# A change to a kernel

A Trainium2 kernel in raw Bass. Each change is traced through the code before it is run; then its result is given, and at the end why.

## The inputs

From the reference program:

~~~python
D_MODEL = 1024
BATCH = 1
SEQ = 256
DEPTH = 2
N_HEADS = 8
N_KV_HEADS = 2
HEAD_DIM = 64
GQA_GROUP = N_HEADS // N_KV_HEADS
WINDOW = 128
ATTN_BLOCK = WINDOW
Q_DIM = N_HEADS * HEAD_DIM
KV_DIM = N_KV_HEADS * HEAD_DIM
N_BUCKETS = 32
MAX_DISTANCE = 128
POOL_WINDOWS = (2, 4, 8, 16)
POOL_GROUPS = 4
POOL_GROUP_DIM = 128
POOL_DIM = POOL_GROUPS * POOL_GROUP_DIM
GMLP_CHUNK = 128
GMLP_GROUPS = 4
GMLP_DIM = 512
GMLP_GROUP_DIM = GMLP_DIM // GMLP_GROUPS
N_BRANCHES = 3
GATE_DIM = N_BRANCHES * D_MODEL
SPLIT_POINTS = (Q_DIM, Q_DIM + KV_DIM, Q_DIM + 2 * KV_DIM, Q_DIM + 2 * KV_DIM + POOL_DIM, Q_DIM + 2 * KV_DIM + POOL_DIM + GMLP_DIM, Q_DIM + 2 * KV_DIM + POOL_DIM + 2 * GMLP_DIM)
IN_DIM = Q_DIM + 2 * KV_DIM + POOL_DIM + 2 * GMLP_DIM + GATE_DIM
PEER_HEADS = 8
N_KEYS = 128
N_EXPERTS = N_KEYS * N_KEYS
PEER_TOPK = 16
PEER_QDIM = 256
PEER_HALF = PEER_QDIM // 2
PEER_BLOCK = 128
EPS = 1e-6
NEG_INF = -1e30
kernel_name = "hybrid_gated_swa_pool_gmlp_peer"
def setup_inputs(seed: int = 0) -> dict:
    key = jax.random.key(seed)
    ks = jax.random.split(key, 24)
    f32 = jnp.float32
    L, D = DEPTH, D_MODEL
    def nrm(k, shape, scale):
        return jax.random.normal(k, shape, f32) * scale
    return {
        "x": nrm(ks[0], (BATCH, SEQ, D), 1.0),
        "rel_bias": nrm(ks[1], (N_BUCKETS, N_HEADS), 0.5),
        "final_gain": 1.0 + nrm(ks[2], (D,), 0.02),
        "attn_norm_gain": 1.0 + nrm(ks[3], (L, D), 0.02),
        "w_in": nrm(ks[4], (L, D, IN_DIM), D ** -0.5),
        "b_gate": nrm(ks[5], (L, GATE_DIM), 0.02),
        "attn_sinks": nrm(ks[6], (L, N_HEADS), 0.5),
        "w_pool": nrm(ks[7], (L, POOL_GROUPS, POOL_GROUP_DIM, POOL_GROUP_DIM), POOL_GROUP_DIM ** -0.5),
        "pool_scale": 1.0 + nrm(ks[8], (L, POOL_DIM), 0.02),
        "gmlp_v_gain": 1.0 + nrm(ks[9], (L, GMLP_DIM), 0.02),
        "w_spatial": nrm(ks[10], (L, GMLP_GROUPS, GMLP_CHUNK, GMLP_CHUNK), GMLP_CHUNK ** -0.5),
        "b_spatial": 1.0 + nrm(ks[11], (L, GMLP_GROUPS, GMLP_CHUNK), 0.02),
        "w_branch_a": nrm(ks[12], (L, Q_DIM, D), Q_DIM ** -0.5),
        "w_branch_b": nrm(ks[13], (L, POOL_DIM, D), POOL_DIM ** -0.5),
        "w_branch_c": nrm(ks[14], (L, GMLP_DIM, D), GMLP_DIM ** -0.5),
        "w_out": nrm(ks[15], (L, D, D), D ** -0.5),
        "ffn_norm_gain": 1.0 + nrm(ks[16], (L, D), 0.02),
        "peer_w_query": nrm(ks[17], (L, D, PEER_HEADS * PEER_QDIM), D ** -0.5),
        "peer_sub_keys1": nrm(ks[18], (L, N_KEYS, PEER_HALF), PEER_HALF ** -0.5),
        "peer_sub_keys2": nrm(ks[19], (L, N_KEYS, PEER_HALF), PEER_HALF ** -0.5),
        "peer_expert_u": nrm(ks[20], (L, N_EXPERTS, D), D ** -0.5),
        "peer_expert_v": nrm(ks[21], (L, N_EXPERTS, D), PEER_HEADS ** -0.5),
    }
def setup_inputs(seed=0):
    import zlib
    import numpy as np
    out = dict(_drawn_inputs(seed))
    spreads = {}
    factors = {'final_gain': 2.777,
     'b_gate': 2.976,
     'attn_sinks': 4.851,
     'gmlp_v_gain': 3.179,
     'b_spatial': 2.674}
    for name, (base, spread) in spreads.items():
        noise = np.random.default_rng([zlib.crc32(name.encode()), seed]).standard_normal(out[name].shape)
        drawn = base * np.exp(spread * noise) if base else spread * noise
        out[name] = __import__('jax').numpy.asarray(drawn.astype(out[name].dtype))
    for name, factor in factors.items():
        out[name] = (out[name] * factor).astype(out[name].dtype)
    return out
~~~

## The kernel

This version passes the check below. Parts that the changes do not touch are left out, as marked.

~~~python
from contextlib import ExitStack
import numpy as np
import concourse.bass as bass
from concourse import mybir
F32 = mybir.dt.float32
F32R = mybir.dt.float32r
U32 = mybir.dt.uint32
ALU = mybir.AluOpType
ACT = mybir.ActivationFunctionType
AX = mybir.AxisListType
P = 128
D = 1024
KD = D // P
S = 256
TT = S // P
DEPTH = 2
HEADS, HD = 8, 64
QC = HEADS * HD // P
WINDOW = 128
BUCKETS, MAX_DIST = 32, 128
GROUPS = 4
POOL_WINDOWS = (2, 4, 8, 16)
PAD = 16
BR = 3
PH, TOPK, NK = 8, 16, 128
HALF_N = 512
EPS = 1e-6
NEG = -1e30
LOW = -3e38
TILE = 1024
RING = 4
STEPS = 4
BODY = 32
T_PARAM = 0
T_Q = T_PARAM + 2
T_K = T_Q + QC
T_V = T_K + 1
T_PZ = T_V + 1
T_GU = T_PZ + GROUPS
T_GV = T_GU + GROUPS
T_MIX = T_GV + 4
MIX_HALF = BR * 6
T_WO = T_MIX + 2 * MIX_HALF
T_WQ = T_WO + 8
T_PU = T_WQ + 2 * PH
PARKED = 40
HELD = 16
EARLY = PARKED + HELD
T_HU = T_PU + PARKED
T_PV = T_HU + HELD
T_HV = T_PV + PARKED
T_MU = T_HV + HELD
NT = T_PU + 2 * NK
assert T_PU % RING == 0 and PARKED % RING == 0 and NK % RING == 0 and RING == 4
MAIN = NK - EARLY
PER = BODY // KD
HIS = NT - 2 - HELD
LOP = T_PV + MAIN
TERMS = ((0, 0), (0, 1), (1, 0))
C_SK = 0
C_WPOOL = C_SK + 2 * NK
C_WSP = C_WPOOL + GROUPS * P
C_AGAIN = C_WSP + GROUPS * P
C_FGAIN = C_AGAIN + KD
C_BGATE = C_FGAIN + KD
C_PSCALE = C_BGATE + BR * KD
C_VGAIN = C_PSCALE + GROUPS
C_SINK = C_VGAIN + GROUPS
C_BSP = C_SINK + HEADS
C_END = C_BSP + GROUPS * P
assert C_END <= 2 * TILE
K_ID = 0
K_IOTA = K_ID + P
K_CINV = K_IOTA + P
K_TRIL = K_CINV + GROUPS * S
K_OH = K_TRIL + P
NDIST = 2 * P + P - 1
K_END = K_OH + NDIST
PLAN = (
# ... lines 80 to 85 left out
NG = len(PLAN)
NBANK = 8
NGV = sum(who == "V" for _, who in PLAN)
NGA = NG - NGV
NCHAIN = 59
NSCAL = 14
def taken_before(group):
    return (sum(who == "V" for _, who in PLAN[:group]), sum(who == "A" for _, who in PLAN[:group]))
def bank_of(group):
    late = first("h2T")
    return group % NBANK if group < late else 4 + (group - late) % 4
def last_in_bank(group):
    if group >= first("h2T"):
        return group - 4 if group - 4 >= first("h2T") else None
    return group - NBANK if group >= NBANK else None
def first(name):
    return [n for n, _ in PLAN].index(name)
def program(nc, x_in, stream, consts_in, rel_in, fgain_in, out):
    ctx = ExitStack()
    with ctx:
        def sb(name, shape, dt=F32):
            return ctx.enter_context(nc.sbuf_tensor(name, shape, dt))
        def sem(name):
            return ctx.enter_context(nc.semaphore(name))
# ... lines 110 to 118 left out
        coef = sb("coef", [P, 2, 2, S], F32R)
        assert nc.sbuf_base == coef_base + 4 * 2 * 2 * S
        ids = sb("ids", [P, 2 * P])
        stat = sb("stat", [P, 16])
        used = [0]
        def part(*shape, dt=F32, at=None):
            n = int(np.prod(shape))
            a = used[0] if at is None else at
            if at is None:
                used[0] += n
            v = area[:, a:a + n]
            if dt != F32:
                v = v.bitcast(dt)
            if len(shape) == 1:
                return v
            names = [f"a{i}" for i in range(len(shape))]
            return v.rearrange(f"p ({' '.join(names)}) -> p {' '.join(names)}", **dict(zip(names[1:], shape[1:])))
        def halves_part(name, *shape):
            a = used[0]
            used[0] = a + 2 * int(np.prod(shape))
            return nc.alloc_sbuf_tensor_at(name, [P, 2, *shape], F32R, offset=area_base + 4 * a)
        gates_t = area[:, :].rearrange("p (e t) -> p e t", t=S)
# ... lines 141 to 172 left out
        used[0] = 2 * TILE
        qqT = part(PH, 2, S)
        used[0] = max(used[0], PARKED * S)
# ... lines 176 to 187 left out
        sel = part(3, TT, P)
        used[0] = max(used[0], used_mix)
        assert used[0] <= S * NK, used[0]
        x_row = x[:, :, :].rearrange("p t d -> p (t d)")
        selT = x_row[:, 0:3 * S].rearrange("p (c t) -> p c t", c=3)
        onehot1 = x_row[:, 3 * S:7 * S].rearrange("p (s u k) -> p s u k", s=STEPS, u=2)
        onehot2 = nc.alloc_sbuf_tensor_at("onehot2", [P, STEPS, 2, NK], F32, offset=coef_base)
        bank = [ctx.enter_context(nc.psum_tensor(f"bank{i}", [P, HALF_N], F32)) for i in range(NBANK)]
        acc = bank[0:4]
        bank_g = bank[4:6]
        bank_u = bank[6:8]
# ... lines 199 to 202 left out
        scratch = nc.dram_tensor("rel_scratch", (HEADS, P, NDIST), F32).ap()
        held = nc.dram_tensor("held_blocks", (HELD, P, S), F32).ap()
        ident = ids[:, K_ID:K_ID + P]
# ... lines 206 to 208 left out
        loaded = [sem(f"loaded{i}") for i in range(RING)]
        tiles_used = sem("tiles_used")
# ... lines 211 to 221 left out
        lo_pool = sem("lo_pool")
        lo_vector = sem("lo_vector")
# ... lines 224 to 231 left out
        groups_done = sem("groups_done")
        taken_v = sem("taken_v")
        taken_a = sem("taken_a")
# ... lines 235 to 245 left out
        sel_ready = sem("sel_ready")
# ... lines 247 to 249 left out
        outer_done = sem("outer_done")
        table_ready = sem("table_ready")
        act_done = sem("act_done")
        parked_ready = sem("parked_ready")
        hi_pool = sem("hi_pool")
        held_stored = [sem(f"held_stored{i}") for i in range(2)]
        held_loaded = [sem(f"held_loaded{i}") for i in range(2)]
        product_ready = sem("product_ready")
        coef_hi = sem("coef_hi")
        coef_ready = sem("coef_ready")
# ... lines 260 to 263 left out
        NQ = S // 2
        NG4 = S // 4
        block = ctx.enter_context(nc.Block())
        @block.sync
        def _(sp):
# ... lines 269 to 271 left out
            sp.dma_start(relx[0:BUCKETS, :], rel_in).then_inc(rel_loaded, 16)
            def load(n, s, l):
                sp.dma_start(ring[:, s, :], stream[bass.ds(l * NT + n, 1)].rearrange("a p c -> (a p) c"))\
                    .then_inc(loaded[s], 16)
            for k in range(2):
                sp.sem_inc(held_stored[k], 16)
            with sp.Fori(0, DEPTH) as l:
                sp.wait_ge(lo_pool, l * LOP + 1)
                sp.wait_ge(lo_vector, l * NK + 1)
                for s in range(RING):
                    load(s, s, l)
                sp.wait_ge(params_ready, l + 1)
                sp.dma_start(maps, consts_in[:, K_CINV:K_OH]).then_inc(maps_loaded, 16)
                sp.wait_ge(rel_written, 16)
                sp.dma_start(bias, bass.AP(scratch.tensor, P - 1, [[NDIST - 1, P], [P * NDIST, HEADS], [1, 2 * P]]))\
                    .then_inc(bias_loaded, 16)
                with sp.Fori(1, T_HU // RING + 1) as r:
                    for s in range(RING):
                        sp.wait_ge(lo_pool, l * LOP + r * RING + (s - RING + 2))
                        load(r * RING + s, s, l)
                with sp.Fori(0, HELD // RING) as r:
                    for s in range(RING):
                        sp.wait_ge(act_done, l * NK + r * RING + (PARKED + s + 1))
                        sp.dma_start(held[bass.ds(r * RING + s, 1)].rearrange("a p t -> (a p) t"), act[:, s % 2, :])\
                            .then_inc(held_stored[s % 2], 16)
                        sp.wait_ge(lo_pool, l * LOP + r * RING + (T_HU + s + 2))
                        load(r * RING + (T_HU + RING + s), s, l)
                for k in range(2):
                    sp.wait_ge(held_stored[k], l * (16 * HELD // 2) + 16 * (HELD // 2 + 1))
                def reload(h, k):
                    sp.dma_start(act[:, k, :], held[bass.ds(h, 1)].rearrange("a p t -> (a p) t")).then_inc(held_loaded[k], 16)
                for k in range(2):
                    reload(k, k)
                with sp.Fori(0, PARKED // RING) as r:
                    for s in range(RING):
                        sp.wait_ge(lo_vector, l * NK + r * RING + (s + 2))
                        load(r * RING + (T_PV + RING + s), s, l)
                def load_held(r, s, more):
                    sp.wait_ge(lo_vector, l * NK + r * RING + (PARKED + s + 2))
                    load(r * RING + (T_HV + RING + s), s, l)
                    if more:
                        sp.wait_ge(coef_ready, l * NK + r * RING + (PARKED + s + 1))
                        reload(r * RING + (s + 2), s % 2)
                with sp.Fori(0, HELD // RING - 1) as r:
                    for s in range(RING):
                        load_held(r, s, True)
                for s in range(RING):
                    load_held(HELD // RING - 1, s, s < 2)
                for s in range(RING):
                    if s in (0, 1, 3):
                        sp.wait_ge(lo_pool, l * LOP + (T_PV + 1 + (1, 2, 0, 3)[s]))
                    else:
                        sp.wait_ge(lo_vector, l * NK + (EARLY + 2))
                    load(T_MU + RING + s, s, l)
                with sp.Fori(2, 2 * MAIN // RING) as r:
                    for s in range(RING):
                        if s % 2:
                            sp.wait_ge(lo_pool, l * LOP + r * 2 + (T_PV + 1 + (s - 1) // 2))
                        else:
                            sp.wait_ge(lo_vector, l * NK + r * 2 + (EARLY - 1 + s // 2))
                        load(r * RING + (T_MU + s), s, l)
            sp.wait_ge(x_ready, 4 * DEPTH + 4)
# ... lines 334 to 339 left out
        def _(pool):
            pool.memset(relx[BUCKETS:BUCKETS + 1, :], NEG).then_inc(rel_low, 1)
            pool.wait_ge(rel_low, 1)
            pool.wait_ge(rel_vector, 1)
            pool.dma_start(scratch, relv.unsqueeze(1).to_broadcast([HEADS, P, NDIST])).then_inc(rel_written, 16)
            pool.wait_ge(consts_loaded, 16)
            pool.sem_inc(lo_pool, 1)
            def subtract(s):
                pool.tensor_tensor(halves[:, s, 1, :], ring[:, s, :], halves[:, s, 0, :].bitcast(F32), ALU.subtract)\
                    .then_inc(lo_pool, 1)
            def low(n, s, l, before=0):
                pool.wait_ge(hi_done, l * HIS + n - (before + 1))
                subtract(s)
            with pool.Fori(0, DEPTH) as l:
                pool.wait_ge(params_ready, l + 1)
                pool.sem_inc(lo_pool, 2)
                low(2, 2, l)
                low(3, 3, l)
                pool.wait_ge(maps_loaded, l * 16 + 16)
                for g in range(GROUPS):
                    i = pool.tensor_tensor(wsp[:, g, :], par[:, C_WSP + g * P:C_WSP + (g + 1) * P], tril, ALU.mult)
                i.then_inc(wsp_ready, 1)
                with pool.Fori(1, T_HU // RING) as r:
                    for s in range(RING):
                        low(r * RING + s, s, l)
                with pool.Fori(0, HELD // RING) as r:
                    for s in range(RING):
                        n = r * RING + (T_HU + s)
                        pool.wait_ge(tiles_used, l * NT + n - (RING - 1))
                        pool.wait_ge(loaded[s], l * (16 * NT // RING) + (n - s) * (16 // RING) + 16)
                        pool.tensor_tensor(halves[:, s, 0, :], ring[:, s, :], stat[:, 12:13].to_broadcast([P, TILE]),
                                           ALU.mult).then_inc(hi_pool, 1)
                        pool.wait_ge(hi_pool, l * HELD + r * RING + (s + 1))
                        subtract(s)
                low(T_MU, 0, l, HELD)
                with pool.Fori(0, (MAIN - 1) // 2) as r:
                    low(r * 4 + (T_MU + 1), 1, l, HELD)
                    low(r * 4 + (T_MU + 3), 3, l, HELD)
                low(NT - 3, 1, l, HELD)
        @block.scalar
        def _(a):
# ... lines 381 to 383 left out
                def squares(i):
                    wait(i)
                    hf, t = divmod(i, TT)
                    h = slice(hf * HALF_N, (hf + 1) * HALF_N)
                    a.activation(hn[:, t, h], x[:, t, h], ACT.Square, accum_out=stat[:, 6 * hf + t:6 * hf + t + 1])\
                        .then_inc(scal, 1)
# ... lines 390 to 401 left out
            with a.Fori(0, DEPTH) as l:
                g = [0]
                next_tile = [2]
                def high(n, s):
                    a.wait_ge(loaded[s], l * (16 * NT // RING) + (n - s) * (16 // RING) + 16)
                    a.activation(halves[:, s, 0, :], ring[:, s, :], ACT.Copy).then_inc(hi_done, 1)
                def high_up_to(last):
                    while next_tile[0] <= last:
                        n = next_tile[0]
                        if n >= RING:
                            a.wait_ge(tiles_used, l * NT + (n - RING + 1))
                        high(n, n % RING)
                        next_tile[0] += 1
                def group(name):
                    while PLAN[g[0]][1] != "A":
                        g[0] += 1
                    assert PLAN[g[0]][0] == name, (PLAN[g[0]], name)
                    a.wait_ge(groups_done, l * NG + (g[0] + 1))
                    g[0] += 1
                    return bank[bank_of(g[0] - 1)]
                def high_rows(name):
                    for c in range(4):
                        n, t = divmod(c, TT)
                        a.wait_ge(taken_v, l * NGV + taken_before(first(name) + c + 1)[0])
                        a.activation(hT[:, 0, 4 * n:4 * n + 4, t * P:(t + 1) * P], turned[:, c], ACT.Copy)\
                            .then_inc(hi_rows, 1)
# ... lines 428 to 495 left out
                for h in range(PH):
                    high_up_to(T_WQ + 2 * h + 1 + 3)
                    b = group("qq")
                    a.activation(qqT[:, h], b[:, :].rearrange("p (c t) -> p c t", c=2), ACT.Copy).then_inc(taken_a, 1)
                for n in range(8):
                    b = group("score")
                    a.activation(row[:, n // 4, 2 * (n % 4):2 * (n % 4) + 2].rearrange("p h c k -> p (h c k)"),
                                 b[:, :], ACT.Copy).then_inc(taken_a, 1)
                def gelu(o, s):
                    a.activation(o, bank_u[s][:, 0:S], ACT.Gelu_apprx_tanh).then_inc(act_done, 1)
                high_up_to(T_PU + RING - 1)
                a.activation(stat[:, 13:14], one, ACT.Gelu_apprx_tanh)
                def park(b, s):
                    gelu(gates_t[:, bass.ds(b, 1), :].rearrange("p e t -> p (e t)"), s % 2)
                with a.Fori(0, PARKED // RING - 1) as r:
                    for s in range(RING):
                        a.wait_ge(tiles_used, l * NT + r * RING + (T_PU + s + 1))
                        high(r * RING + (T_PU + RING + s), s)
                        park(r * RING + s, s)
                for s in range(RING):
                    a.wait_ge(tiles_used, l * NT + (T_HU - RING + s + 1))
                    park(PARKED - RING + s, s)
                a.wait_ge(shifted_ready, l + 1)
                a.activation(sel[:, 2], sel[:, 2], ACT.Exp).then_inc(gexp_ready, 1)
                for t in range(TT):
                    b = group("sel")
                    a.activation(selT[:, :, t * P:(t + 1) * P], b[:, 0:3 * P].rearrange("p (c t) -> p c t", c=3),
                                 ACT.Copy).then_inc(taken_a, 1)
                a.wait_ge(taken_a, l * NGA + NGA)
                a.activation(stat[:, 13:14], one, ACT.Gelu_apprx_tanh)
                with a.Fori(0, NQ // BODY) as j:
                    def square(q):
                        if q >= STEPS:
                            a.wait_ge(outer_done, l * NQ + j * BODY + (q - STEPS + 1))
                        a.activation(onehot1[:, q % STEPS, 1, :], iota, ACT.Square,
                                     bias=selT[:, 0, bass.ds(j * (2 * BODY) + (2 * q + 1), 1)], scale=-1.0)\
                            .then_inc(square_done, 1)
                    def onehot(q):
                        a.wait_ge(square_done, l * NQ + j * BODY + (q + 1))
                        rows = onehot1[:, q % STEPS, 1, :]
                        a.activation(rows, rows, ACT.Relu, bias=one, scale=-4.0).then_inc(onehot_ready, 1)
                    def table(g4):
                        a.wait_ge(outer_done, l * NQ + j * BODY + 2 * (g4 + 1))
                        a.activation(gates_t[:, PARKED:, bass.ds(j * (2 * BODY) + 4 * g4, 4)],
                                     bank_g[g4 % 2][:, :].rearrange("p (t e) -> p e t", t=4)[:, PARKED:, :], ACT.Copy)\
                            .then_inc(table_ready, 1)
                    def hold(i):
                        a.wait_ge(tiles_used, l * NT + j * PER + (T_HU + i + 1))
                        a.wait_ge(held_stored[i % 2], l * (16 * HELD // 2) + j * (16 * PER // 2) + 16 * (i // 2 + 1))
                        gelu(act[:, i % 2, :], i % 2)
# ... lines 546 to 560 left out
                with a.Fori(0, EARLY // RING) as r:
                    for s in range(RING):
                        a.wait_ge(tiles_used, l * NT + r * RING + (T_PV + s + 1))
                        high(r * RING + (T_PV + RING + s), s)
                def main(p, s, block=None, last=False):
                    a.wait_ge(tiles_used, l * NT + p + (T_MU + 1))
                    if not last:
                        high(p + (T_MU + RING), s)
                    if block is not None:
                        k = 1 if s == 1 else 0
                        a.wait_ge(coef_ready, l * NK + block - 1)
                        gelu(act[:, k, :], k)
                main(0, 0, EARLY)
# ... lines 574 to 585 left out
        def _(v):
# ... lines 587 to 593 left out
            with v.Fori(0, DEPTH) as l:
                links = [1]
                def link(ins):
                    links[0] += 1
                    ins.then_inc(chain, 1)
                    v.wait_ge(chain, l * NCHAIN + links[0])
                g = [0]
                def group(name):
                    while PLAN[g[0]][1] != "V":
                        g[0] += 1
                    assert PLAN[g[0]][0] == name, (PLAN[g[0]], name)
                    v.wait_ge(groups_done, l * NG + (g[0] + 1))
                    g[0] += 1
                    return bank[bank_of(g[0] - 1)]
                def halve(halves, full):
                    link(v.tensor_copy(halves[0], full))
                    return v.tensor_tensor(halves[1], full, halves[0].bitcast(F32), ALU.subtract)
# ... lines 611 to 623 left out
                def rstd(n, at, to):
                    v.wait_ge(root_ready, l * 3 + n)
                    v.reciprocal(stat[:, to:to + 2], stat[:, at:at + 2]).then_inc(rstd_ready, 1)
                    v.wait_ge(rstd_ready, l * 3 + n)
                def diagonals():
                    for t in range(TT):
                        i = v.tensor_scalar(diag[:, t, :], ident, stat[:, 4 + t:5 + t], None, ALU.mult)
                    i.then_inc(diag_ready, 1)
# ... lines 632 to 726 left out
                def then_search(ins):
                    links[0] += 1
                    ins.then_inc(chain, 1)
                    v.wait_ge(chain, l * NCHAIN + links[0])
                    v.memset(stat[:, 14:15], 0.0)
# ... lines 732 to 786 left out
                for t in range(TT):
                    i = v.tensor_tensor(gate[:, t], gate[:, t], gs[:, t].unsqueeze(2).to_broadcast([P, PH, TOPK]), ALU.mult)
                i.then_inc(sel_ready, 1)
                with v.Fori(0, NQ // BODY) as j:
                    v.wait_ge(taken_a, l * NGA + NGA)
                    v.wait_ge(act_done, l * NK + PARKED)
                    def onehots(q):
                        s = q % STEPS
                        if q >= STEPS:
                            v.wait_ge(outer_done, l * NQ + j * BODY + (q - STEPS + 1))
                        for u in range(2):
                            key1, key2, weight = (selT[:, c, bass.ds(j * (2 * BODY) + (2 * q + u), 1)] for c in range(3))
                            if u == 0:
                                v.tensor_scalar(onehot1[:, s, 0, :], iota, key1, None, ALU.is_equal)
                            i = v.tensor_scalar(onehot2[:, s, u, :], iota, key2, weight, ALU.is_equal, ALU.mult)
                        i.then_inc(onehots_ready, 1)
                    def gate_parked(g4):
                        v.wait_ge(table_ready, l * NG4 + j * (BODY // 2) + (g4 + 1))
                        place = gates_t[:, 0:PARKED, bass.ds(j * (2 * BODY) + 4 * g4, 4)]
                        v.tensor_tensor(place, bank_g[g4 % 2][:, :].rearrange("p (t e) -> p e t", t=4)[:, 0:PARKED, :],
                                        place, ALU.mult).then_inc(parked_ready, 1)
                    for q in range(BODY):
                        onehots(q)
                        if q % 2 == 0 and q >= 4:
                            gate_parked(q // 2 - 2)
                    gate_parked(BODY // 2 - 2)
                    gate_parked(BODY // 2 - 1)
                def low(b, n, s):
                    v.wait_ge(hi_done, l * HIS + n - (HELD + 1))
                    v.tensor_tensor(halves[:, s, 1, :], ring[:, s, :], halves[:, s, 0, :].bitcast(F32), ALU.subtract)\
                        .then_inc(lo_vector, 1)
                def parked(b, k, s, reuse):
                    low(b, b + T_PV, s)
                    if reuse:
                        v.wait_ge(tiles_used, l * NT + b + (T_PV - 1))
                    full = gates_t[:, bass.ds(b, 1), :].rearrange("p e t -> p (e t)")
                    v.tensor_copy(coef[:, k, 0, :], full).then_inc(coef_hi, 1)
                    v.wait_ge(coef_hi, l * NK + b + 1)
                    v.tensor_tensor(coef[:, k, 1, :], full, coef[:, k, 0, :].bitcast(F32), ALU.subtract)\
                        .then_inc(coef_ready, 1)
                v.wait_ge(parked_ready, l * NG4 + NG4)
                for b in range(RING):
                    parked(b, b % 2, b % RING, b >= 2)
                with v.Fori(1, PARKED // RING) as r:
                    for s in range(RING):
                        parked(r * RING + s, s % 2, s, True)
                def gated(b, k, n, s, used_at, held=False):
                    low(b, n, s)
                    if held:
                        v.wait_ge(held_loaded[k], l * (16 * HELD // 2) + (b - (PARKED + k)) * (16 // 2) + 16)
                    else:
                        v.wait_ge(act_done, l * NK + b + 1)
                    full = act[:, k, :]
                    v.tensor_tensor(full, full, gates_t[:, bass.ds(b, 1), :].rearrange("p e t -> p (e t)"),
                                    ALU.mult).then_inc(product_ready, 1)
                    v.wait_ge(product_ready, l * (NK - PARKED) + b - (PARKED - 1))
                    v.wait_ge(tiles_used, l * NT + used_at)
                    v.tensor_copy(coef[:, k, 0, :], full).then_inc(coef_hi, 1)
                    v.wait_ge(coef_hi, l * NK + b + 1)
                    v.tensor_tensor(coef[:, k, 1, :], full, coef[:, k, 0, :].bitcast(F32), ALU.subtract)\
                        .then_inc(coef_ready, 1)
                with v.Fori(0, HELD // RING) as r:
                    for s in range(RING):
                        b = r * RING + (PARKED + s)
# ... lines 851 to 857 left out
                gated(NK - 1, 1, NT - 1, 3, NT - 3)
                v.wait_ge(tiles_used, l * NT + NT)
                for hf in range(2):
                    for t in range(TT):
# ... lines 862 to 864 left out
            v.wait_ge(root_ready, 3 * DEPTH + 1)
            v.reciprocal(stat[:, 4:6], stat[:, 2:4]).then_inc(rstd_ready, 1)
            v.wait_ge(fgain_loaded, 16)
            v.wait_ge(rstd_ready, 3 * DEPTH + 1)
# ... lines 869 to 872 left out
        def _(pe):
            pe.wait_ge(consts_loaded, 16)
            pe.wait_ge(rel_loaded, 32)
            pe.wait_ge(rel_low, 1)
            pe.matmul(bank[0][0:HEADS, 0:NDIST], relx, oh, start=True, stop=True).then_inc(rel_product, 1)
            pe.wait_ge(rel_vector, 1)
            with pe.Fori(0, DEPTH) as l:
                g = [0]
                def group(name):
                    assert PLAN[g[0]][0] == name, (PLAN[g[0]], name)
                    prev = last_in_bank(g[0])
                    if prev is not None:
                        tv, ta = taken_before(prev + 1)
                        if PLAN[prev][1] == "V":
                            pe.wait_ge(taken_v, l * NGV + tv)
                        else:
                            pe.wait_ge(taken_a, l * NGA + ta)
                    g[0] += 1
                    return bank[bank_of(g[0] - 1)]
                def tile(n, k):
                    pe.wait_ge(lo_pool, l * LOP + n + 2)
                    return halves[:, n % RING].rearrange("p h (k c) -> p h k c", k=k)
                def product(o, stationary, moving, begin=True, end=True):
                    for n, (a, b) in enumerate(TERMS):
                        i = pe.matmul(o, stationary[a], moving[b], start=begin and n == 0, stop=end and n == len(TERMS) - 1)
                        first_of = i if n == 0 else first_of
                    return first_of, i
                def columns(n, o, second=None):
                    w = tile(n, KD)
                    for k in range(KD):
                        if second is not None and k == KD // 2:
                            pe.wait_ge(scaled, second)
                        one, i = product(o, (w[:, 0, k], w[:, 1, k]), (hT[:, 0, k], hT[:, 1, k]), k == 0, k == KD - 1)
                        if k == 0:
                            one.then_inc(tiles_used, 1)
                    return i
                def transpose_rows(name):
                    for n in range(2):
                        for t in range(TT):
                            b = group(name)
                            for k in range(4):
                                i = pe.matmul(b[:, k * P:(k + 1) * P], x[:, t, (4 * n + k) * P:(4 * n + k + 1) * P],
                                              diag[:, t, :], start=True, stop=True)
                            i.then_inc(groups_done, 1)
# ... lines 917 to 1065 left out
                def u_product(s, k, opens=False, chunks=range(KD)):
                    w = halves[:, s].rearrange("p h (k c) -> p h k c", k=KD)
                    for c in chunks:
                        one, i = product(bank_u[k][:, 0:S], (w[:, 0, c], w[:, 1, c]), (hT[:, 0, c], hT[:, 1, c]), c == 0,
                                         c == KD - 1)
                        if opens and c == 0:
                            one.then_inc(tiles_used, 1)
                    if chunks[-1] == KD - 1:
                        i.then_inc(tiles_used, 1)
                def v_product(b, s, k):
                    pe.wait_ge(lo_vector, l * NK + b + 2)
                    pe.wait_ge(coef_ready, l * NK + b + 1)
                    for t in range(TT):
                        for a, e in TERMS:
                            for hf in range(2):
                                i = pe.matmul(acc[2 * t + hf][:, :], coef[:, k, a, t * P:(t + 1) * P],
                                              halves[:, s, e, hf * HALF_N:(hf + 1) * HALF_N], start=False, stop=True,
                                              skip_group_check=True)
                    i.then_inc(tiles_used, 1)
                pe.wait_ge(taken_a, l * NGA + NGA - 2)
                for s in range(RING):
                    pe.wait_ge(lo_pool, l * LOP + (T_PU + s + 2))
                    if s >= 2:
                        pe.wait_ge(act_done, l * NK + (s - 1))
                    u_product(s, s % 2, opens=s == 0)
                with pe.Fori(1, PARKED // RING) as r:
                    for s in range(RING):
                        pe.wait_ge(lo_pool, l * LOP + r * RING + (T_PU + s + 2))
                        pe.wait_ge(act_done, l * NK + r * RING + (s - 1))
                        u_product(s, s % 2)
                pe.wait_ge(sel_ready, l + 1)
                for t in range(TT):
                    b = group("sel")
                    for c in range(3):
                        i = pe.transpose(b[:, c * P:(c + 1) * P], sel[:, c, t, :], ident)
                    i.then_inc(groups_done, 1)
                assert g[0] == NG
                with pe.Fori(0, NQ // BODY) as j:
                    for q in range(BODY):
                        s, g4 = q % STEPS, q // 2
                        pe.wait_ge(onehots_ready, l * NQ + j * BODY + (q + 1))
                        pe.wait_ge(onehot_ready, l * NQ + j * BODY + (q + 1))
                        if q % 2 == 0 and g4 >= 2:
                            pe.wait_ge(parked_ready, l * NG4 + j * (BODY // 2) + (g4 - 1))
                        for u in range(2):
                            o = (2 * q + u) % 4 * NK
                            i = pe.matmul(bank_g[g4 % 2][:, o:o + NK], onehot1[:, s, u, :], onehot2[:, s, u, :],
                                          start=True, stop=True)
                        i.then_inc(outer_done, 1)
                        if q % 2 == 0:
                            continue
                        block_of, c = q // KD, q % KD - 1
                        if c == 0:
                            pe.wait_ge(lo_pool, l * LOP + j * PER + (T_HU + block_of + 2))
                            pe.wait_ge(act_done, l * NK + j * PER + (PARKED + block_of - 1))
                        u_product(block_of, block_of % 2, chunks=[c, c + 1])
                with pe.Fori(0, EARLY // RING) as r:
                    for s in range(RING):
                        v_product(r * RING + s, s, s % 2)
                def u_main(b, s, k):
                    pe.wait_ge(lo_pool, l * LOP + b + (T_PV - EARLY + 2))
                    pe.wait_ge(act_done, l * NK + b - 1)
                    u_product(s, k)
# ... lines 1129 to 1160 left out
    def cols(w, c0, n):
        return w[:, c0:c0 + n * P].reshape(KD, P, n, P).transpose(2, 1, 0, 3).reshape(n, P, TILE)
# ... lines 1163 to 1203 left out
def kernel(**inputs):
# ... lines 1205 to 1215 left out
    args = [nc.dram_tensor(f"in_{n}", a.shape, mybir.dt.from_np(a.dtype), kind="ExternalInput").ap()
            for n, a in arrays.items()]
    out = nc.dram_tensor("out_y", (1, S, D), F32, kind="ExternalOutput").ap()
# ... lines 1219 to 1222 left out
~~~

## The check

Each version is built for the chip and then run in the instruction-level simulator with its race detector on. The run must end, and the outputs must be finite and agree with the reference within bounds. A version can fail by a data race, a semaphore race, a deadlock, NaN or inf, wrong values, a read of memory that it has not written, or a refusal by the build. The simulator fills memory that was never written with NaN and refuses most reads of bytes that still belong to an earlier tile.

## Change 1, to the kernel above

~~~diff
--- before.py
+++ after.py
@@ -172,7 +172,6 @@
         used_mix = used[0]
         used[0] = 2 * TILE
         qqT = part(PH, 2, S)
-        used[0] = max(used[0], PARKED * S)
         row = part(TT, PH, 2, NK)
         val = part(TT, PH, 2, TOPK)
         idx = part(TT, PH, 2, TOPK, dt=U32)
@@ -201,7 +200,7 @@
         relv = act_row[0:HEADS, HEADS:HEADS + NDIST]
         oh = area[0:BUCKETS + 1, S * NK - NDIST:S * NK]
         scratch = nc.dram_tensor("rel_scratch", (HEADS, P, NDIST), F32).ap()
-        held = nc.dram_tensor("held_blocks", (HELD, P, S), F32).ap()
+        held = nc.dram_tensor("held_blocks", (EARLY, P, S), F32).ap()
         ident = ids[:, K_ID:K_ID + P]
         iota = ids[:, K_IOTA:K_IOTA + P]
         cinv = maps[:, 0:GROUPS * S].rearrange("p (g t) -> p g t", g=GROUPS)
@@ -250,7 +249,6 @@
         outer_done = sem("outer_done")
         table_ready = sem("table_ready")
         act_done = sem("act_done")
-        parked_ready = sem("parked_ready")
         hi_pool = sem("hi_pool")
         held_stored = [sem(f"held_stored{i}") for i in range(2)]
         held_loaded = [sem(f"held_loaded{i}") for i in range(2)]
@@ -282,41 +280,50 @@
                     load(s, s, l)
                 sp.wait_ge(params_ready, l + 1)
                 sp.dma_start(maps, consts_in[:, K_CINV:K_OH]).then_inc(maps_loaded, 16)
+                for s in range(RING):
+                    sp.wait_ge(lo_pool, l * LOP + (s + 2))
+                    load(RING + s, s, l)
                 sp.wait_ge(rel_written, 16)
                 sp.dma_start(bias, bass.AP(scratch.tensor, P - 1, [[NDIST - 1, P], [P * NDIST, HEADS], [1, 2 * P]]))\
                     .then_inc(bias_loaded, 16)
-                with sp.Fori(1, T_HU // RING + 1) as r:
+                with sp.Fori(2, T_PU // RING + 1) as r:
                     for s in range(RING):
                         sp.wait_ge(lo_pool, l * LOP + r * RING + (s - RING + 2))
                         load(r * RING + s, s, l)
-                with sp.Fori(0, HELD // RING) as r:
+                def store(b, k):
+                    sp.wait_ge(act_done, l * NK + b + 1)
+                    sp.dma_start(held[bass.ds(b, 1)].rearrange("a p t -> (a p) t"), act[:, k, :])\
+                        .then_inc(held_stored[k], 16)
+                def load_behind(r, s):
+                    sp.wait_ge(lo_pool, l * LOP + r * RING + (T_PU + s + 2))
+                    load(r * RING + (T_PU + RING + s), s, l)
+                for s in range(RING):
+                    load_behind(0, s)
+                    if s >= 2:
+                        store(s - 2, s % 2)
+                with sp.Fori(1, EARLY // RING) as r:
                     for s in range(RING):
-                        sp.wait_ge(act_done, l * NK + r * RING + (PARKED + s + 1))
-                        sp.dma_start(held[bass.ds(r * RING + s, 1)].rearrange("a p t -> (a p) t"), act[:, s % 2, :])\
-                            .then_inc(held_stored[s % 2], 16)
-                        sp.wait_ge(lo_pool, l * LOP + r * RING + (T_HU + s + 2))
-                        load(r * RING + (T_HU + RING + s), s, l)
+                        load_behind(r, s)
+                        store(r * RING + (s - 2), s % 2)
                 for k in range(2):
-                    sp.wait_ge(held_stored[k], l * (16 * HELD // 2) + 16 * (HELD // 2 + 1))
-                def reload(h, k):
-                    sp.dma_start(act[:, k, :], held[bass.ds(h, 1)].rearrange("a p t -> (a p) t")).then_inc(held_loaded[k], 16)
+                    store(EARLY - 2 + k, k)
+                for k in range(2):
+                    sp.wait_ge(held_stored[k], l * (8 * EARLY) + 16 * (EARLY // 2 + 1))
+                def reload(b, k):
+                    sp.dma_start(act[:, k, :], held[bass.ds(b, 1)].rearrange("a p t -> (a p) t")).then_inc(held_loaded[k], 16)
                 for k in range(2):
                     reload(k, k)
-                with sp.Fori(0, PARKED // RING) as r:
+                def load_v(r, s, more):
+                    sp.wait_ge(lo_vector, l * NK + r * RING + (s + 2))
+                    load(r * RING + (T_PV + RING + s), s, l)
+                    if more:
+                        sp.wait_ge(coef_ready, l * NK + r * RING + (s + 1))
+                        reload(r * RING + (s + 2), s % 2)
+                with sp.Fori(0, EARLY // RING - 1) as r:
                     for s in range(RING):
-                        sp.wait_ge(lo_vector, l * NK + r * RING + (s + 2))
-                        load(r * RING + (T_PV + RING + s), s, l)
-                def load_held(r, s, more):
-                    sp.wait_ge(lo_vector, l * NK + r * RING + (PARKED + s + 2))
-                    load(r * RING + (T_HV + RING + s), s, l)
-                    if more:
-                        sp.wait_ge(coef_ready, l * NK + r * RING + (PARKED + s + 1))
-                        reload(r * RING + (s + 2), s % 2)
-                with sp.Fori(0, HELD // RING - 1) as r:
-                    for s in range(RING):
-                        load_held(r, s, True)
+                        load_v(r, s, True)
                 for s in range(RING):
-                    load_held(HELD // RING - 1, s, s < 2)
+                    load_v(EARLY // RING - 1, s, s < 2)
                 for s in range(RING):
                     if s in (0, 1, 3):
                         sp.wait_ge(lo_pool, l * LOP + (T_PV + 1 + (1, 2, 0, 3)[s]))
@@ -340,10 +347,11 @@
         def _(pool):
             pool.memset(relx[BUCKETS:BUCKETS + 1, :], NEG).then_inc(rel_low, 1)
             pool.wait_ge(rel_low, 1)
+            pool.sem_inc(lo_pool, 1)
             pool.wait_ge(rel_vector, 1)
+            pool.wait_ge(loaded[RING - 1], 16)
             pool.dma_start(scratch, relv.unsqueeze(1).to_broadcast([HEADS, P, NDIST])).then_inc(rel_written, 16)
             pool.wait_ge(consts_loaded, 16)
-            pool.sem_inc(lo_pool, 1)
             def subtract(s):
                 pool.tensor_tensor(halves[:, s, 1, :], ring[:, s, :], halves[:, s, 0, :].bitcast(F32), ALU.subtract)\
                     .then_inc(lo_pool, 1)
@@ -501,28 +509,29 @@
                     b = group("score")
                     a.activation(row[:, n // 4, 2 * (n % 4):2 * (n % 4) + 2].rearrange("p h c k -> p (h c k)"),
                                  b[:, :], ACT.Copy).then_inc(taken_a, 1)
-                def gelu(o, s):
-                    a.activation(o, bank_u[s][:, 0:S], ACT.Gelu_apprx_tanh).then_inc(act_done, 1)
+                def gelu(k):
+                    a.activation(act[:, k, :], bank_u[k][:, 0:S], ACT.Gelu_apprx_tanh).then_inc(act_done, 1)
+                def park(r, s):
+                    a.wait_ge(tiles_used, l * NT + r * RING + (T_PU + s + 1))
+                    a.wait_ge(held_stored[s % 2], l * (8 * EARLY) + r * (8 * RING) + 16 * (s // 2 + 1))
+                    gelu(s % 2)
                 high_up_to(T_PU + RING - 1)
                 a.activation(stat[:, 13:14], one, ACT.Gelu_apprx_tanh)
-                def park(b, s):
-                    gelu(gates_t[:, bass.ds(b, 1), :].rearrange("p e t -> p (e t)"), s % 2)
                 with a.Fori(0, PARKED // RING - 1) as r:
                     for s in range(RING):
                         a.wait_ge(tiles_used, l * NT + r * RING + (T_PU + s + 1))
                         high(r * RING + (T_PU + RING + s), s)
-                        park(r * RING + s, s)
-                for s in range(RING):
-                    a.wait_ge(tiles_used, l * NT + (T_HU - RING + s + 1))
-                    park(PARKED - RING + s, s)
+                        park(r, s)
                 a.wait_ge(shifted_ready, l + 1)
                 a.activation(sel[:, 2], sel[:, 2], ACT.Exp).then_inc(gexp_ready, 1)
-                for t in range(TT):
-                    b = group("sel")
-                    a.activation(selT[:, :, t * P:(t + 1) * P], b[:, 0:3 * P].rearrange("p (c t) -> p c t", c=3),
-                                 ACT.Copy).then_inc(taken_a, 1)
+                for s in range(RING):
+                    if s == RING - 1:
+                        for t in range(TT):
+                            b = group("sel")
+                            a.activation(selT[:, :, t * P:(t + 1) * P], b[:, 0:3 * P].rearrange("p (c t) -> p c t", c=3),
+                                         ACT.Copy).then_inc(taken_a, 1)
+                    park(PARKED // RING - 1, s)
                 a.wait_ge(taken_a, l * NGA + NGA)
-                a.activation(stat[:, 13:14], one, ACT.Gelu_apprx_tanh)
                 with a.Fori(0, NQ // BODY) as j:
                     def square(q):
                         if q >= STEPS:
@@ -536,13 +545,13 @@
                         a.activation(rows, rows, ACT.Relu, bias=one, scale=-4.0).then_inc(onehot_ready, 1)
                     def table(g4):
                         a.wait_ge(outer_done, l * NQ + j * BODY + 2 * (g4 + 1))
-                        a.activation(gates_t[:, PARKED:, bass.ds(j * (2 * BODY) + 4 * g4, 4)],
-                                     bank_g[g4 % 2][:, :].rearrange("p (t e) -> p e t", t=4)[:, PARKED:, :], ACT.Copy)\
+                        a.activation(gates_t[:, :, bass.ds(j * (2 * BODY) + 4 * g4, 4)],
+                                     bank_g[g4 % 2][:, :].rearrange("p (t e) -> p e t", t=4), ACT.Copy)\
                             .then_inc(table_ready, 1)
                     def hold(i):
                         a.wait_ge(tiles_used, l * NT + j * PER + (T_HU + i + 1))
-                        a.wait_ge(held_stored[i % 2], l * (16 * HELD // 2) + j * (16 * PER // 2) + 16 * (i // 2 + 1))
-                        gelu(act[:, i % 2, :], i % 2)
+                        a.wait_ge(held_stored[i % 2], l * (8 * EARLY) + j * (8 * PER) + (8 * PARKED + 16 * (i // 2 + 1)))
+                        gelu(i % 2)
                     for q in range(BODY):
                         if q % 2 == 0 and q >= 4:
                             table(q // 2 - 2)
@@ -569,7 +578,7 @@
                     if block is not None:
                         k = 1 if s == 1 else 0
                         a.wait_ge(coef_ready, l * NK + block - 1)
-                        gelu(act[:, k, :], k)
+                        gelu(k)
                 main(0, 0, EARLY)
                 with a.Fori(0, MAIN // 2 - 2) as r:
                     main(r * 4 + 1, 1, r * 2 + (EARLY + 1))
@@ -789,7 +798,6 @@
                 i.then_inc(sel_ready, 1)
                 with v.Fori(0, NQ // BODY) as j:
                     v.wait_ge(taken_a, l * NGA + NGA)
-                    v.wait_ge(act_done, l * NK + PARKED)
                     def onehots(q):
                         s = q % STEPS
                         if q >= STEPS:
@@ -800,54 +808,31 @@
                                 v.tensor_scalar(onehot1[:, s, 0, :], iota, key1, None, ALU.is_equal)
                             i = v.tensor_scalar(onehot2[:, s, u, :], iota, key2, weight, ALU.is_equal, ALU.mult)
                         i.then_inc(onehots_ready, 1)
-                    def gate_parked(g4):
-                        v.wait_ge(table_ready, l * NG4 + j * (BODY // 2) + (g4 + 1))
-                        place = gates_t[:, 0:PARKED, bass.ds(j * (2 * BODY) + 4 * g4, 4)]
-                        v.tensor_tensor(place, bank_g[g4 % 2][:, :].rearrange("p (t e) -> p e t", t=4)[:, 0:PARKED, :],
-                                        place, ALU.mult).then_inc(parked_ready, 1)
                     for q in range(BODY):
                         onehots(q)
-                        if q % 2 == 0 and q >= 4:
-                            gate_parked(q // 2 - 2)
-                    gate_parked(BODY // 2 - 2)
-                    gate_parked(BODY // 2 - 1)
                 def low(b, n, s):
                     v.wait_ge(hi_done, l * HIS + n - (HELD + 1))
                     v.tensor_tensor(halves[:, s, 1, :], ring[:, s, :], halves[:, s, 0, :].bitcast(F32), ALU.subtract)\
                         .then_inc(lo_vector, 1)
-                def parked(b, k, s, reuse):
-                    low(b, b + T_PV, s)
-                    if reuse:
-                        v.wait_ge(tiles_used, l * NT + b + (T_PV - 1))
-                    full = gates_t[:, bass.ds(b, 1), :].rearrange("p e t -> p (e t)")
-                    v.tensor_copy(coef[:, k, 0, :], full).then_inc(coef_hi, 1)
-                    v.wait_ge(coef_hi, l * NK + b + 1)
-                    v.tensor_tensor(coef[:, k, 1, :], full, coef[:, k, 0, :].bitcast(F32), ALU.subtract)\
-                        .then_inc(coef_ready, 1)
-                v.wait_ge(parked_ready, l * NG4 + NG4)
-                for b in range(RING):
-                    parked(b, b % 2, b % RING, b >= 2)
-                with v.Fori(1, PARKED // RING) as r:
-                    for s in range(RING):
-                        parked(r * RING + s, s % 2, s, True)
                 def gated(b, k, n, s, used_at, held=False):
                     low(b, n, s)
                     if held:
-                        v.wait_ge(held_loaded[k], l * (16 * HELD // 2) + (b - (PARKED + k)) * (16 // 2) + 16)
+                        v.wait_ge(held_loaded[k], l * (8 * EARLY) + (b - k) * 8 + 16)
                     else:
                         v.wait_ge(act_done, l * NK + b + 1)
                     full = act[:, k, :]
                     v.tensor_tensor(full, full, gates_t[:, bass.ds(b, 1), :].rearrange("p e t -> p (e t)"),
                                     ALU.mult).then_inc(product_ready, 1)
-                    v.wait_ge(product_ready, l * (NK - PARKED) + b - (PARKED - 1))
+                    v.wait_ge(product_ready, l * NK + b + 1)
                     v.wait_ge(tiles_used, l * NT + used_at)
                     v.tensor_copy(coef[:, k, 0, :], full).then_inc(coef_hi, 1)
                     v.wait_ge(coef_hi, l * NK + b + 1)
                     v.tensor_tensor(coef[:, k, 1, :], full, coef[:, k, 0, :].bitcast(F32), ALU.subtract)\
                         .then_inc(coef_ready, 1)
-                with v.Fori(0, HELD // RING) as r:
+                with v.Fori(0, EARLY // RING) as r:
+                    v.wait_ge(table_ready, l * NG4 + NG4)
                     for s in range(RING):
-                        b = r * RING + (PARKED + s)
+                        b = r * RING + s
                         gated(b, s % 2, b + T_PV, s, b + (T_PV - 1), held=True)
                 gated(EARLY, 0, T_MU + 2, 2, T_MU - 1)
                 gated(EARLY + 1, 1, T_MU + 4, 0, T_MU)
@@ -1088,25 +1073,30 @@
                     if s >= 2:
                         pe.wait_ge(act_done, l * NK + (s - 1))
                     u_product(s, s % 2, opens=s == 0)
-                with pe.Fori(1, PARKED // RING) as r:
+                def parked(r, s):
+                    pe.wait_ge(lo_pool, l * LOP + r * RING + (T_PU + s + 2))
+                    pe.wait_ge(act_done, l * NK + r * RING + (s - 1))
+                    u_product(s, s % 2)
+                with pe.Fori(1, PARKED // RING - 1) as r:
                     for s in range(RING):
-                        pe.wait_ge(lo_pool, l * LOP + r * RING + (T_PU + s + 2))
-                        pe.wait_ge(act_done, l * NK + r * RING + (s - 1))
-                        u_product(s, s % 2)
-                pe.wait_ge(sel_ready, l + 1)
-                for t in range(TT):
-                    b = group("sel")
-                    for c in range(3):
-                        i = pe.transpose(b[:, c * P:(c + 1) * P], sel[:, c, t, :], ident)
-                    i.then_inc(groups_done, 1)
-                assert g[0] == NG
+                        parked(r, s)
+                for s in range(RING):
+                    if s == RING - 1:
+                        pe.wait_ge(sel_ready, l + 1)
+                        for t in range(TT):
+                            b = group("sel")
+                            for c in range(3):
+                                i = pe.transpose(b[:, c * P:(c + 1) * P], sel[:, c, t, :], ident)
+                            i.then_inc(groups_done, 1)
+                        assert g[0] == NG
+                    parked(PARKED // RING - 1, s)
                 with pe.Fori(0, NQ // BODY) as j:
                     for q in range(BODY):
                         s, g4 = q % STEPS, q // 2
                         pe.wait_ge(onehots_ready, l * NQ + j * BODY + (q + 1))
                         pe.wait_ge(onehot_ready, l * NQ + j * BODY + (q + 1))
                         if q % 2 == 0 and g4 >= 2:
-                            pe.wait_ge(parked_ready, l * NG4 + j * (BODY // 2) + (g4 - 1))
+                            pe.wait_ge(table_ready, l * NG4 + j * (BODY // 2) + (g4 - 1))
                         for u in range(2):
                             o = (2 * q + u) % 4 * NK
                             i = pe.matmul(bank_g[g4 % 2][:, o:o + NK], onehot1[:, s, u, :], onehot2[:, s, u, :],
~~~

### Trace

1. Hunks in diff order.
- Area layout: the padding `max(used[0], PARKED * S)` goes, so `row`, `val`, `idx`, `sel` move down.
- DRAM `held` grows from HELD to EARLY blocks.
- `parked_ready` is deleted.
- SP: tiles 4 to 7 load before the bias DMA; the stream loop is split; all 56 early blocks are stored from `act` and reloaded.
- Pool: `lo_pool` is raised earlier; a wait on `loaded[3]` is added before the scratch DMA.
- ACT: `park` writes `act[:, k]` instead of `gates_t`; the sel copies move before the last park; `table` copies all 128 experts; `hold` has new constants.
- DVE: the `act_done` wait, `gate_parked` and `parked` go; `gated` runs from block 0; the `product_ready` base changes.
- PE: the last parked trip is peeled around the sel transposes; `parked_ready` becomes `table_ready`.

2. Constants: T_PU=80, T_HU=120, T_PV=136, T_HV=176, T_MU=192, NT=336, EARLY=56, MAIN=72, LOP=208, NQ=128, BODY=32, so the outer loop has 4 trips per layer.

3. Layout. `qqT` spans floats 2048 to 6143, so `row` now begins at 6144 and no longer at 10240. The padding kept the search buffers off the parked blocks `gates_t[:, 0:40]`. Parks no longer write there, and the full `table` comes only after sel is transposed. The total shrinks. What the mixing phase leaves at 6144 and above is in left-out lines and is not judged.

4. SP start. Tiles 4 to 7 wait for `lo_pool` at 2, 3, 4, 5. Pool supplies 1, then 2 through `sem_inc`, then `low(2)` and `low(3)`, giving 5. Loop r=2..20 loads tiles 8 to 83, each waiting for n-2. `load_behind` r=0..13 loads 84 to 139, ending at T_PV+3 as before. No tile is skipped or doubled.

5. Pool start. Does `pool.wait_ge(loaded[RING - 1], 16)` close a cycle? SP loads tile 3 after `lo_pool >= 1`, now raised earlier, and `lo_vector >= 1`, whose first increment is in left-out DVE lines. Tile 7 cannot meet this wait, since its load needs `lo_pool >= 5`. No cycle shows in the printed lines.

6. Store counts. `held_stored[k]` starts at 16 and gains 28*16=448 per layer. Park b=4r+s waits for `r*32 + 16*(s//2+1)`: b=2 waits for 32, the initial 16 plus store 0; b=39 waits for 320. Hold i=0 waits for `8*40+16`=336, which is stores through block 38. SP's final wait is 16*29=464=448+16. These agree.

7. Can SP's stores and ACT's parks lock? Park b needs store b-2, issued after `load_behind` for index b, which needs tile index b's low half; PE has already used it. Store b-2 needs `act_done` b-1, which is done. At b=0 and 1 the initial increments serve. In trip 9, PE runs 36, 37, 38, then sel, then 39. ACT runs the exp, parks 36 to 38, the sel copies, then park 39. PE 38 needs `act_done >= 37`, given by park 36. PE then waits for `sel_ready`, and DVE needs only `gexp_ready`, issued before those parks. This clears.

8. Reload counts. `held_loaded[k]` waits for `(b-k)*8+16`: b=0 gives 16, b=2 gives 32, b=55 gives 448. Reload b+2 follows `coef_ready >= b+1`, after `full` has been read. `product_ready` is now raised once for each of 128 blocks, so `l*NK + b + 1` fits.

9. PSUM banks 4 and 5 over a trip boundary. PE's g4=0 and 1 have no `table_ready` wait. Formerly DVE's closing `gate_parked(15)` preceded the next `onehots_ready`. Now the cover has to be ACT's: tables 14 and 15 ahead of the next trip's `onehot`, on a queue the Trainium skill calls strict FIFO. The end of ACT's trip is in left-out lines, so this stays open, not a finding.

10. What else went with `gate_parked`? Its wait was `v.wait_ge(table_ready, l * NG4 + j * (BODY // 2) + (g4 + 1))`. With g4=15 this came at the end of every trip, and table 15 itself waits for `outer_done >= j*32 + 32`. So DVE left trip j only after every outer product of j had been made.

11. Is slot 0 still protected in the next trip? The DVE code there is fully printed: `if q >= STEPS: v.wait_ge(outer_done, l * NQ + j * BODY + (q - STEPS + 1))`. For q=0..3 there is no wait. By hand with l=0, j=0: q=28 waits for 25, q=29 for 26, q=30 for 27, q=31 for 28. A count of 28 means products 0 to 27 are done. Trip j=1 then opens with `taken_a >= NGA`, already met, and `onehots(0)` writes `onehot1[:, 0, 0, :]` and `onehot2[:, 0, u, :]`.

12. The reader of slot 0 is PE's q=28 of trip 0: `pe.matmul(bank_g[g4 % 2][:, o:o + NK], onehot1[:, s, u, :], onehot2[:, s, u, :], ...)` with s=0. It raises `outer_done` to 29, and DVE waits for 29 nowhere before that write. Slots 1, 2 and 3 fare likewise against q=29, 30, 31. PE's q=28 also waits for ACT's `onehot_ready >= 29` and, since g4=14, `table_ready >= 13`, so it can easily trail DVE.

13. Could another wait close it? ACT's tables wait on `outer_done`, but DVE reads no ACT semaphore inside the loop. A loop edge on DVE says nothing about PE; the skill's overview has the engines run in parallel and meet only through semaphores. The middle trips j=1, 2 to 3 repeat the hole. After j=3, `v.wait_ge(table_ready, l * NG4 + NG4)` in the gated loop closes the coef alias, which is too late for the boundaries inside.

14. Remaining places. `table` copies fp32 PSUM to SBUF on ACT, which is legal. PE's `table_ready` wait of g4-1 covers table g4-2 inside a trip. Sel transposes wait on the earlier bank's taker through `group`.

15. Forecast: the counts and the store and reload chain hold, while the write-after-read on the one-hot slots at each trip boundary has lost its only ordering wait. The first boundary, j=0 to 1 in layer 0, should be reported as a data race between DVE's `onehots(0)` and PE's product 28. Wrong values would be the secondary effect.

Verdict before the run: it fails with a data race (chance of passing: 5 in 100).

### Result

The version failed with a data race.

~~~text
RaceCondition: Single-core race (core 0)
WRITE(x) without proper synchronization with prior op READ(x) which is PE instruction #3052, but this WRITE is only synchronized with PE instructions through #3045.
Prior Instruction I-7921 :  PE Matmult wait:S[table_ready]>=R[PE_tmp_7918] out=[dt.float32@bank4_set:[[512, 128], [1, 128]]] in=[dt.float32@onehot2_53_set:[[1024, 128], [1, 128]], dt.float32@x_set+768:[[2048, 128], [1, 128]]] start_tensor_calc=True stop_tensor_calc=True tile_size=(128, 128) tile_position=(0, 0) 
Current Instruction I-3285 : DVE TensorScalarPtr out=[dt.float32@x_set+768:[[2048, 128], [1, 128]]] in=[dt.float32@ids_set+128:[[256, 128], [1, 128]], dt.float32@x_set:R[DVE_tmp_3290][[2048, 128], [1, 1]]] op0=AluOpType.is_equal reverse0=False op1=AluOpType.bypass reverse1=False apply_transpose=False is_tensor_scalar_addr=False is_scalar_tensor_tensor=False is_tensor_tensor_scan=False negate_second_output=False 
~~~

## Trying a fix

Steps 10 to 12 found it: PE's READ #3052, on bank4 with a `table_ready` wait, is product 28; DVE's WRITE, synchronized only through #3045, is the next trip's `onehots(0)` at `x_set+768`. Restoring the deleted closing `table_ready` wait covers all four slots and step 9's banks.

~~~diff
--- before.py
+++ after.py
@@ -811,4 +811,5 @@
                     for q in range(BODY):
                         onehots(q)
+                    v.wait_ge(table_ready, l * NG4 + j * (BODY // 2) + BODY // 2)
                 def low(b, n, s):
                     v.wait_ge(hi_done, l * HIS + n - (HELD + 1))
~~~

Table 15 waits for `outer_done` at `j * BODY + 32`, so DVE leaves a trip only after all its products and all 16 tables, as before the change. The counts are 16, 32, 48 and 64 per layer, and the last equals `NG4`. None of those tables needs DVE's next trip, so no cycle should arise. The remaining risk is a hidden fault in later trips, the reload phase or layer 1, whose stores and counts agree by hand. Chance of passing: 87 in 100.

The patched version passed the check.

The run confirms that the restored wait closes every trip boundary in the simulator; the patched version was not run on a chip. It cures the fault but orders more than the slots need: slot 0 needs only product 28, while DVE now waits for the trip's last products and tables. `v.wait_ge(outer_done, l * NQ + j * BODY)` at the trip's head would protect the slots without waiting for the tables; it was not run, and it would leave step 9's banks to ACT's queue order. That no table needs DVE's next trip rests partly on left-out ACT lines.

## Why change 1 failed

The deciding rule, that engines run in parallel and are ordered only by semaphores, is in the overview of the Trainium skill. In the passing kernel `gate_parked(15)` protected the slots: it waited for table 15, which waits for `outer_done` at j*32+32. A chip could be harmed too: PE may read a new one-hot row (not run).

The trace in hindsight. The forecast was right, and by the real cause; steps 10 to 12 decided it. Step 13 is false in "DVE reads no ACT semaphore inside the loop": `v.wait_ge(taken_a, l * NGA + NGA)` stands in it and `taken_a` is ACT's, though already met, so the finding stands. Step 3's "The total shrinks" is not shown, since `used[0] = max(used[0], used_mix)` sets the total and `used_mix` comes from left-out lines. Step 7's "DVE needs only `gexp_ready`" rests on left-out lines. Step 9's doubt is covered in the patched version, where DVE waits for tables 14 and 15 before the next `onehots_ready`; the run does not show whether ACT's queue order alone would have served. The counts of steps 4 to 8 did not trip the simulator.

To carry over. When a removed block held a wait on another engine's progress, look for what it ordered across the loop edge: run the last trip's final slot uses against the next trip's first writes, especially where a guard such as `if q >= STEPS` skips the wait.
